# A change to a kernel

A Trainium2 kernel in Tile for eight cores. Each change is traced through the code before it is run; then its result is given, and at the end why.

## The inputs

From the reference program:

~~~python
D_MODEL = 2048
BATCH = 1
SEQ = 256
DEPTH = 1
HEAD_DIM = 128
N_ATT_HEADS = D_MODEL // (2 * HEAD_DIM)
N_RET_HEADS = D_MODEL // (2 * HEAD_DIM)
D_ATT = N_ATT_HEADS * HEAD_DIM
D_RET = N_RET_HEADS * HEAD_DIM
D_MIX = D_ATT + D_RET
D_IN_PROJ = 3 * D_ATT + 4 * D_RET
DILATED_PATTERNS = ((128, 1), (512, 4), (2048, 16))
RET_CHUNK = 128
D_FF = -(-(8 * D_MODEL) // (3 * 256)) * 256
EPS = 1e-6
kernel_name = 'hybrid_dilated_attn_retention_block'
_drawn_inputs = setup_float32
def setup_float32(seed: int = 0) -> dict:
    key = jax.random.key(0)
    ks = jax.random.split(key, 16)
    f32 = jnp.float32
    nrm = lambda k, shape, scale: jax.random.normal(k, shape, f32) * scale
    gain = lambda k, shape: 1.0 + 0.01 * jax.random.normal(k, shape, f32)
    base = np.log(-np.log(1.0 - 2.0 ** (-5.0 - np.arange(N_RET_HEADS)))).astype(np.float32)
    base = jnp.asarray(base)[None, :]
    return {
        'x': jax.random.normal(ks[0], (BATCH, SEQ, D_MODEL), f32),
        'norm_mix_w': gain(ks[1], (DEPTH, D_MODEL)),
        'w_in': nrm(ks[2], (DEPTH, D_MODEL, D_IN_PROJ), D_MODEL ** -0.5),
        'ret_decay_fwd': base + 0.05 * jax.random.normal(ks[3], (DEPTH, N_RET_HEADS), f32),
        'ret_decay_bwd': base + 0.05 * jax.random.normal(ks[4], (DEPTH, N_RET_HEADS), f32),
        'ret_norm_w': gain(ks[5], (DEPTH, D_RET)),
        'w_out': nrm(ks[6], (DEPTH, D_MIX, D_MODEL), D_MIX ** -0.5),
        'norm_ffn_w': gain(ks[7], (DEPTH, D_MODEL)),
        'w_gate': nrm(ks[8], (DEPTH, D_MODEL, D_FF), D_MODEL ** -0.5),
        'w_up': nrm(ks[9], (DEPTH, D_MODEL, D_FF), D_MODEL ** -0.5),
        'w_down': nrm(ks[10], (DEPTH, D_FF, D_MODEL), D_FF ** -0.5),
        'norm_final_w': gain(ks[11], (D_MODEL,)),
    }
def setup_float32(seed=0):
    import zlib
    import numpy as np
    out = dict(_drawn_inputs(seed))
    spreads = {}
    factors = {'norm_mix_w': 5.845, 'ret_norm_w': 8.0, 'norm_ffn_w': 8.0, 'norm_final_w': 5.812}
    for name, (base, spread) in spreads.items():
        noise = np.random.default_rng([zlib.crc32(name.encode()), seed]).standard_normal(out[name].shape)
        drawn = base * np.exp(spread * noise) if base else spread * noise
        out[name] = __import__('jax').numpy.asarray(drawn.astype(out[name].dtype))
    for name, factor in factors.items():
        out[name] = (out[name] * factor).astype(out[name].dtype)
    return out
def setup_inputs():
    return {k: jnp.asarray(v).astype(jnp.bfloat16) for k, v in setup_float32(0).items()}
~~~

## The kernel

This version passes the check below.

~~~python
import numpy as np
from concourse import bass, mybir
ACT = mybir.ActivationFunctionType
ALU = mybir.AluOpType
AX = mybir.AxisListType
BF = mybir.dt.bfloat16
F32 = mybir.dt.float32
E = mybir.EngineType
CORES = ("core_a", "core_b", "hbm")
EPS = 1e-6
GROUPS = [list(range(8))]
def input_shard_spec():
    return {
        "w_out": (None, None, CORES),
        "w_gate": (None, None, CORES),
        "w_up": (None, None, CORES),
        "w_down": (None, None, CORES),
    }
def kernel(tc, ins, outs):
    nc = tc.nc
    sync = mybir.DependencyInfo(mybir.DependencyClass.Sync, mybir.DependencyReason.DATA)
    def after(inst, first):
        tc.add_manual_dep(inst.ins, first.ins.name, sync, reason="pace")
    pos = np.arange(128)[:, None, None] + 128 * np.arange(2)[None, :, None]
    ad = np.abs(np.arange(256)[None, None, :] - pos)
    count = (ad <= 64).astype(np.float32) + (ad % 4 == 0) + (ad % 16 == 0)
    lncount = np.where(count > 0, np.log(np.maximum(count, 1)), -30000.0).astype(np.float16)
    d_lnc = nc.inline_tensor(lncount, name="k_lncount")
    roles = np.zeros((8, 9), np.float32)
    for r in range(8):
        att = 1.0 - r % 2
        ret = 1.0 - att
        h = 2 * (r // 2)
        roles[r] = [-(2.0 ** -(h + 1)), -(2.0 ** -(h + 2)), att, ret, -att, -30000.0 * ret, ret / 128.0, ret * EPS, -1.0 if att else -0.5]
    d_roles = nc.inline_tensor(roles, name="k_roles")
    with tc.sbuf_pool(name="sb", bufs=1) as sb, tc.psum_pool(name="ps", bufs=1) as ps:
        def T(shape, dt, name, tag=None, bufs=None):
            return sb.tile(shape, dt, name=name, tag=tag or name, bufs=bufs or 1)
        def P(bank, shape=(128, 512), dt=F32):
            return ps.tile(list(shape), dt, name=f"bank{bank}", tag=f"bank{bank}")
        mix_all = [T([128, 8, 256], BF, f"mix_all{c}") for c in range(2)]
        h_all = [T([128, 8, 256], BF, f"h_all{c}") for c in range(2)]
        ss_all = T([128, 8, 2], F32, "ss_all")
        act_all = [T([128, 8, 256], BF, f"act_all{b}") for b in range(5)]
        actm_all = T([64, 8, 256], BF, "actm_all")
        fin_all = [T([128, 8, 129], F32, f"fin_all{t}") for t in range(2)]
        shared = [*mix_all, *h_all, ss_all, *act_all, actm_all, *fin_all]
        with tc.collective(replica_groups=GROUPS, shared_outs=[s[:] for s in shared], sems=16) as cc, tc.manual_schedule(engines={E.PE, E.Activation, E.DVE, E.SP}):
            nsem = [0]
            def gather(dst, src, pattern="R p f -> S p R f"):
                s = cc.sems[nsem[0]]
                nsem[0] += 1
                inc = cc.remote_dma_broadcast_einops(dst, src, remote_sem=s, repeat=pattern)
                cc.wait_inc(s, inc, acquire=[dst])
            x = ins["x"][0]
            vecs = T([20, 128], BF, "vecs")
            xt = [T([128, 2048], BF, f"x{t}") for t in range(2)]
            def load_x(q_, t, hf):
                q_.dma_start(out=xt[t][:, hf * 1024:(hf + 1) * 1024], in_=x[t * 128:(t + 1) * 128, hf * 1024:(hf + 1) * 1024])
            load_x(nc.sync, 0, 0)
            load_x(nc.sync, 1, 0)
            nc.scalar.dma_start(out=vecs[0:16, :], in_=ins["norm_mix_w"][0].rearrange("(k p) -> k p", p=128))
            ones = T([128, 256], BF, "ones")
            nc.vector.memset(ones[:], 1.0)
            mhalf = T([128, 2], F32, "mhalf")
            nc.vector.memset(mhalf[:], -0.5)
            pid = nc.sync.partition_id()
            pair = (pid // 2) * 2
            pid_a = nc.scalar.partition_id()
            pair_a = (pid_a // 2) * 2
            dec = T([1, 4], BF, "dec")
            row = T([1, 13], F32, "row")
            nc.scalar.dma_start(out=row[:, 4:13], in_=d_roles[bass.ds(pid_a, 1), :])
            nc.scalar.dma_start(out=dec[:, 0:2], in_=ins["ret_decay_fwd"][:, bass.ds(pair_a, 2)])
            nc.scalar.dma_start(out=dec[:, 2:4], in_=ins["ret_decay_bwd"][:, bass.ds(pair_a, 2)])
            nc.scalar.dma_start(out=vecs[16:18, :], in_=ins["norm_ffn_w"][0, bass.ds(pid_a * 256, 256)].rearrange("(k p) -> k p", p=128))
            nc.scalar.dma_start(out=vecs[18:20, :], in_=ins["ret_norm_w"][0, bass.ds(pair_a * 128, 256)].rearrange("(k p) -> k p", p=128))
            warm = T([128, 2], F32, "warm")
            nc.scalar.activation(out=warm[:], in_=mhalf[:], func=ACT.Exp)
            w_in = ins["w_in"][0].rearrange("(k p) c -> p k c", p=128)
            col0 = (pid % 2) * 3072 + pair * 128
            win = {}
            def load_w(ty, kh):
                w = T([128, 8, 256], BF, f"win{ty}{kh}")
                nc.sync.dma_start(out=w[:], in_=w_in[:, kh * 8:(kh + 1) * 8, bass.ds(col0 + ty * 1024, 256)])
                win[ty, kh] = w
            load_w(0, 0)
            load_x(nc.sync, 0, 1)
            load_x(nc.sync, 1, 1)
            load_w(1, 0)
            load_w(0, 1)
            load_w(1, 1)
            lnc_t = T([128, 512], mybir.dt.float16, "lnc_t")
            nc.sync.dma_start(out=lnc_t[:], in_=d_lnc[:, :, :].rearrange("p t f -> p (t f)"))
            for ty in (2, 3):
                for kh in range(2):
                    load_w(ty, kh)
            def W(ty, k):
                return win[ty, k // 8][:, k % 8]
            xo = T([128, 2, 256], BF, "xo")
            nc.sync.dma_start(out=xo[:], in_=x[:, bass.ds(pid * 256, 256)].rearrange("(t p) c -> p t c", p=128))
            wout = T([128, 8, 2, 256], BF, "wout")
            wo_v = ins["w_out"][0].rearrange("(k h p) c -> p k h c", p=128, h=2)
            for hh in range(2):
                nc.sync.dma_start(out=wout[:, :, hh], in_=wo_v[:, :, hh])
            ident = T([128, 128], BF, "ident")
            nc.gpsimd.memset(ident[:], 0.0)
            nc.gpsimd.affine_select(out=ident[:], in_=ident[:], compare_op=ALU.not_equal, fill=1.0, base=0, pattern=[[-1, 128]], channel_multiplier=1)
            dist = T([128, 512], F32, "dist")
            nc.gpsimd.iota(dist[:].rearrange("p (t f) -> p t f", t=2), pattern=[[-128, 2], [1, 256]], base=0, channel_multiplier=-1, allow_small_or_imprecise_dtypes=True)
            onesf = T([128, 128], F32, "onesf")
            nc.vector.memset(onesf[:], 1.0)
            identf = T([128, 128], F32, "identf")
            nc.vector.tensor_copy(out=identf[:], in_=ident[:])
            def rsqrt(out, ss, n, w):
                nc.vector.tensor_scalar(out=out, in0=ss, scalar1=1.0 / n, scalar2=EPS, op0=ALU.mult, op1=ALU.add)
                nc.gpsimd.tensor_tensor(out=out, in0=out, in1=mhalf[:, 0:w], op=ALU.pow)
            def diag(col, name):
                dg = T([128, 2, 128], F32, "dg" + name, "dg")
                for t in range(2):
                    nc.vector.tensor_scalar(out=dg[:, t], in0=identf[:], scalar1=col[:, t:t + 1], scalar2=None, op0=ALU.mult)
                return dg
            def spread(bank, dg, name):
                p = P(bank, (128, 256))
                nc.tensor.matmul(p[:], lhsT=onesf[:], rhs=dg[:].rearrange("p t f -> p (t f)"), start=True, stop=True)
                o = T([128, 256], F32, "spread" + name)
                nc.scalar.activation(out=o[:], in_=p[:], func=ACT.Copy)
                return o
            def keep_warm(bank, n):
                p = P(bank, (128, 256))
                for i in range(n):
                    nc.tensor.matmul(p[:], lhsT=ones[:, 0:128], rhs=ones[:], start=True, stop=True)
            keep_warm(7, 6)
            pd = T([128, 512], F32, "pd")
            nd = T([128, 512], F32, "nd")
            nc.vector.tensor_scalar(out=pd[:], in0=dist[:], scalar1=0.0, scalar2=None, op0=ALU.max)
            nc.vector.tensor_scalar(out=nd[:], in0=dist[:], scalar1=-1.0, scalar2=0.0, op0=ALU.mult, op1=ALU.max)
            nc.vector.tensor_tensor(out=dist[:], in0=pd[:], in1=nd[:], op=ALU.add)
            pv = P(6, (128, 32), BF)
            nc.tensor.transpose(pv[:, 0:16], vecs[0:16, :], ident[0:16, 0:16])
            wcol = T([128, 20], F32, "wcol")
            nc.vector.tensor_copy(out=wcol[:, 0:16], in_=pv[:, 0:16])
            ss4 = T([128, 2, 2], F32, "ss4")
            junk = T([128, 1024], BF, "junk", "decay0")
            nT = [T([128, 4, 256], BF, f"nT{g}") for g in range(4)]
            def turn_x(pt, t, hf):
                for g in range(2):
                    for kk in range(4):
                        k = hf * 8 + g * 4 + kk
                        nc.tensor.transpose(pt[g][:, kk, t * 128:(t + 1) * 128], xt[t][:, k * 128:(k + 1) * 128], ident[:])
            def square(t, hf):
                nc.scalar.activation(out=junk[:], in_=xt[t][:, hf * 1024:(hf + 1) * 1024], func=ACT.Square, accum_out=ss4[:, t, hf:hf + 1])
            def scale_v(g, p, k0, k1):
                nc.vector.tensor_tensor(out=nT[g][:, k0:k1], in0=p[:, k0:k1], in1=wcol[:, g * 4 + k0:g * 4 + k1].unsqueeze(2).to_broadcast([128, k1 - k0, 256]), op=ALU.mult)
            def scale_s(g, p, k0, k1):
                for kk in range(k0, k1):
                    nc.scalar.activation(out=nT[g][:, kk], in_=p[:, kk], func=ACT.Copy, scale=wcol[:, g * 4 + kk:g * 4 + kk + 1])
            def proj_T(bank, ty, hh, k0=0, k1=16, dst=None):
                dst = dst or P(bank, (128, 256))
                for k in range(k0, k1):
                    nc.tensor.matmul(dst[:], lhsT=W(ty, k)[:, hh * 128:(hh + 1) * 128], rhs=nT[k // 4][:, k % 4], start=(k == 0), stop=(k == 15))
                return dst
            def proj_V(bank, t, k0=0, k1=16, dst=None):
                dst = dst or P(bank, (128, 256))
                for k in range(k0, k1):
                    nc.tensor.matmul(dst[:], lhsT=nT[k // 4][:, k % 4, t * 128:(t + 1) * 128], rhs=W(2, k), start=(k == 0), stop=(k == 15))
                return dst
            bias = [T([128, 512], F32, f"bias{h}") for h in range(2)]
            decay = [T([128, 512], F32, f"decay{h}") for h in range(2)]
            sc = 128.0 ** -0.5
            q = T([128, 2, 256], BF, "q")
            kt_ = T([128, 2, 256], BF, "k")
            def table_b(h):
                nc.gpsimd.tensor_scalar(out=bias[h][:], in0=dist[:], scalar1=cst[:, 4 + h:5 + h], scalar2=None, op0=ALU.mult)
                nc.gpsimd.tensor_tensor(out=bias[h][:], in0=bias[h][:], in1=lnc_t[:], op=ALU.add)
            def table_d(h):
                nc.vector.tensor_scalar(out=decay[h][:], in0=nd[:], scalar1=cst[:, h:h + 1], scalar2=None, op0=ALU.mult)
                nc.vector.scalar_tensor_tensor(out=decay[h][:], in0=pd[:], scalar=cst[:, 2 + h:3 + h], in1=decay[h][:], op0=ALU.mult, op1=ALU.add)
                nc.scalar.activation(out=decay[h][:], in_=decay[h][:], func=ACT.Exp)
            def evac(dst, src, s):
                nc.vector.scalar_tensor_tensor(out=dst, in0=src[:], scalar=s, in1=rb[:], op0=ALU.mult, op1=ALU.mult)
            pt0 = [P(b, (128, 4, 256), BF) for b in (0, 1)]
            turn_x(pt0, 0, 0)
            turn_x(pt0, 1, 0)
            nc.scalar.activation(out=row[:, 0:4], in_=dec[:], func=ACT.Exp)
            scale_v(0, pt0[0], 0, 4)
            scale_s(1, pt0[1], 0, 4)
            keep_warm(7, 5)
            square(0, 0)
            square(1, 0)
            pq = [proj_T(2, 0, 0, 0, 8)]
            nc.vector.tensor_scalar(out=row[:, 0:4], in0=row[:, 0:4], scalar1=-1.0, scalar2=None, op0=ALU.mult)
            pvb = P(5, (128, 32), BF)
            nc.tensor.transpose(pvb[:, 0:20], vecs[:], ident[0:20, 0:20])
            nc.vector.tensor_copy(out=wcol[:, 16:20], in_=pvb[:, 16:20])
            p_row = P(0, (128, 16))
            nc.tensor.matmul(p_row[:, 0:13], lhsT=onesf[0:1, :], rhs=row[:], start=True, stop=True)
            cst = T([128, 13], F32, "cst")
            nc.vector.tensor_copy(out=cst[:], in_=p_row[:, 0:13])
            is_a, is_r, neg_a, off, r128, reps = (cst[:, 6 + i:7 + i] for i in range(6))
            pq.append(proj_T(3, 0, 1, 0, 8))
            pt1 = [P(b, (128, 4, 256), BF) for b in (6, 7)]
            turn_x(pt1, 0, 1)
            turn_x(pt1, 1, 1)
            square(0, 1)
            square(1, 1)
            table_d(0)
            scale_v(2, pt1[0], 0, 4)
            scale_v(3, pt1[1], 0, 4)
            pk = [proj_T(4, 1, 0, 0, 8)]
            pk.append(proj_T(5, 1, 1, 0, 8))
            rstd = T([128, 2], F32, "rstd")
            nc.vector.tensor_tensor(out=rstd[:], in0=ss4[:, :, 0], in1=ss4[:, :, 1], op=ALU.add)
            rsqrt(rstd[:], rstd[:], 2048, 2)
            table_b(0)
            table_b(1)
            nc.vector.tensor_scalar(out=wcol[:, 18:20], in0=wcol[:, 18:20], scalar1=is_r, scalar2=0.5, op0=ALU.mult, op1=ALU.mult)
            nc.vector.tensor_scalar(out=wcol[:, 18:20], in0=wcol[:, 18:20], scalar1=is_a, scalar2=None, op0=ALU.add)
            proj_T(None, 0, 0, 8, 16, pq[0])
            dgx = diag(rstd, "x")
            proj_T(None, 0, 1, 8, 12, pq[1])
            rb = spread(1, dgx, "x")
            proj_T(None, 0, 1, 12, 16, pq[1])
            table_d(1)
            evac(q[:, 0], pq[0], sc)
            evac(q[:, 1], pq[1], sc)
            proj_T(None, 1, 0, 8, 16, pk[0])
            evac(kt_[:, 0], pk[0], 1.0)
            proj_T(None, 1, 1, 8, 14, pk[1])
            def scores(h):
                p = P(h, (128, 2, 256))
                for t in range(2):
                    nc.tensor.matmul(p[:, t], lhsT=q[:, h, t * 128:(t + 1) * 128], rhs=kt_[:, h], start=(t == 0), stop=True, skip_group_check=True)
                return p
            mx = T([128, 2, 2], F32, "mx")
            den = T([128, 2, 2], F32, "den")
            ex, mm, pp = [], [], []
            def soft(h, p):
                lgt = T([128, 2, 256], F32, f"lgt{h}", "gu", 2)
                e = T([128, 2, 256], BF, f"e{h}")
                for t in range(2):
                    nc.vector.tensor_tensor_reduce(out=lgt[:, t], in0=p[:, t], in1=bias[h][:, t * 256:(t + 1) * 256], scale=1.0, scalar=-3.0e38, op0=ALU.add, op1=ALU.max, accum_out=mx[:, h, t:t + 1])
                nc.vector.tensor_scalar(out=mx[:, h], in0=mx[:, h], scalar1=neg_a, scalar2=off, op0=ALU.mult, op1=ALU.add)
                for t in range(2):
                    nc.scalar.activation(out=e[:, t], in_=lgt[:, t], func=ACT.Exp, scale=is_a, bias=mx[:, h, t:t + 1], accum_out=den[:, h, t:t + 1])
                m = T([128, 2, 256], BF, f"m{h}", "mfree", 2)
                nc.vector.scalar_tensor_tensor(out=m[:], in0=p[:], scalar=is_r, in1=decay[h][:].rearrange("p (t f) -> p t f", t=2), op0=ALU.mult, op1=ALU.mult)
                ex.append(e)
                mm.append(m)
            def probs(h):
                w = T([128, 2, 256], BF, f"p{h}")
                nc.vector.tensor_tensor(out=w[:], in0=ex[h][:], in1=mm[h][:], op=ALU.add)
                nc.vector.tensor_scalar(out=den[:, h], in0=den[:, h], scalar1=reps, scalar2=None, op0=ALU.add)
                pp.append(w)
            def turn(h, bank):
                p = P(bank, (128, 2, 256), BF)
                for t in range(2):
                    for kt in range(2):
                        nc.tensor.transpose(p[:, kt, t * 128:(t + 1) * 128], pp[h][:, t, kt * 128:(kt + 1) * 128], ident[:])
                o = T([128, 2, 256], BF, f"pT{h}")
                nc.scalar.activation(out=o[:], in_=p[:], func=ACT.Copy)
                return o
            s0 = scores(0)
            proj_T(None, 1, 1, 14, 16, pk[1])
            evac(kt_[:, 1], pk[1], 1.0)
            soft(0, s0)
            vv = T([128, 2, 256], BF, "v")
            half = proj_V(6, 0, 0, 6)
            s1 = scores(1)
            soft(1, s1)
            probs(0)
            pv0 = proj_V(6, 0, 6, 16, half)
            half = proj_V(7, 1, 0, 4)
            pT = [turn(0, 2)]
            nc.scalar.activation(out=vv[:, 0], in_=pv0[:], func=ACT.Copy, scale=rstd[:, 0:1])
            probs(1)
            half = proj_V(7, 1, 4, 12, half)
            pT.append(turn(1, 3))
            pv1 = proj_V(7, 1, 12, 16, half)
            nc.scalar.activation(out=vv[:, 1], in_=pv1[:], func=ACT.Copy, scale=rstd[:, 1:2])
            half = proj_T(0, 3, 0, 0, 5)
            ssr = T([128, 2, 2], F32, "ssr")
            zz = T([128, 2, 2], F32, "zz")
            def outs_(h, bank):
                p = P(bank, (128, 2, 128))
                for t in range(2):
                    for kt in range(2):
                        nc.tensor.matmul(p[:, t], lhsT=pT[h][:, kt, t * 128:(t + 1) * 128], rhs=vv[:, kt, h * 128:(h + 1) * 128], start=(t == 0 and kt == 0), stop=(kt == 1), skip_group_check=True)
                sq = T([128, 128], BF, "sq")
                for t in range(2):
                    nc.scalar.activation(out=sq[:], in_=p[:, t], func=ACT.Square, accum_out=ssr[:, h, t:t + 1])
                nc.vector.scalar_tensor_tensor(out=zz[:, h], in0=ssr[:, h], scalar=r128, in1=den[:, h], op0=ALU.mult, op1=ALU.add)
                nc.gpsimd.tensor_tensor(out=zz[:, h], in0=zz[:, h], in1=cst[:, 12:13].to_broadcast([128, 2]), op=ALU.pow)
                return p
            def norm(h, p):
                o = T([128, 2, 128], F32, f"orn{h}")
                for t in range(2):
                    nc.vector.tensor_scalar(out=o[:, t], in0=p[:, t], scalar1=zz[:, h, t:t + 1], scalar2=None, op0=ALU.mult)
                return o
            def back(h, bank, o):
                p = P(bank, (128, 256))
                for t in range(2):
                    nc.tensor.transpose(p[:, t * 128:(t + 1) * 128], o[:, t], identf[:])
                u = T([128, 256], F32, f"u{h}")
                nc.scalar.activation(out=u[:], in_=p[:], func=ACT.Copy, scale=wcol[:, 18 + h:19 + h])
                return u
            gs, th = [], []
            def gate(h, p):
                g = T([128, 256], F32, f"gs{h}")
                t = T([128, 256], F32, f"th{h}")
                nc.vector.scalar_tensor_tensor(out=g[:], in0=p[:], scalar=is_r, in1=rb[:], op0=ALU.mult, op1=ALU.mult)
                nc.scalar.activation(out=t[:], in_=g[:], func=ACT.Tanh, scale=0.5)
                gs.append(g)
                th.append(t)
            def mixed(h, u):
                m = T([128, 256], BF, f"mix{h}")
                nc.vector.scalar_tensor_tensor(out=gs[h][:], in0=gs[h][:], scalar=is_a, in1=u[:], op0=ALU.add, op1=ALU.mult)
                last = nc.vector.scalar_tensor_tensor(out=m[:], in0=th[h][:], scalar=1.0, in1=gs[h][:], op0=ALU.add, op1=ALU.mult)
                gather(mix_all[h][:], m[:])
                return last
            po0 = outs_(0, 4)
            po1 = outs_(1, 5)
            pg0 = proj_T(0, 3, 0, 5, 16, half)
            o0 = norm(0, po0)
            gate(0, pg0)
            half = proj_T(1, 3, 1, 0, 4)
            u0 = back(0, 6, o0)
            o1 = norm(1, po1)
            half = proj_T(1, 3, 1, 4, 10, half)
            u1 = back(1, 7, o1)
            mixed(0, u0)
            pg1 = proj_T(1, 3, 1, 10, 16, half)
            gate(1, pg1)
            gate_a = mixed(1, u1)
            nc.scalar.activation(out=warm[:], in_=rstd[:], func=ACT.Silu)
            p_h = [P(2, (128, 256)), P(3, (128, 256))]
            for c in range(2):
                for t in range(2):
                    nc.tensor.matmul(p_h[c][:, t * 128:(t + 1) * 128], lhsT=xo[:, t, c * 128:(c + 1) * 128], rhs=ident[:], start=(t == 0), stop=False, skip_group_check=True)
            keep_warm(6, 14)
            for hh in range(2):
                for c in range(2):
                    for r in range(8):
                        k = r // 2 + 4 * (r % 2)
                        nc.tensor.matmul(p_h[c][:], lhsT=wout[:, k, hh, c * 128:(c + 1) * 128], rhs=mix_all[hh][:, r], start=False, stop=(hh == 1 and r == 7), skip_group_check=True)
            hb = T([128, 2, 256], BF, "hb")
            hw = [T([128, 256], BF, f"hw{c}") for c in range(2)]
            hsq = T([128, 2, 256], BF, "hsq", "mfree", 2)
            for c in range(2):
                gate_h = nc.vector.tensor_scalar(out=hw[c][:], in0=p_h[c][:], scalar1=wcol[:, 16 + c:17 + c], scalar2=None, op0=ALU.mult)
                gather(h_all[c][:], hw[c][:])
                nc.scalar.activation(out=hsq[:, c], in_=p_h[c][:], func=ACT.Square)
            for c in range(2):
                nc.scalar.activation(out=hb[:, c], in_=p_h[c][:], func=ACT.Copy)
            p_ss = P(4, (128, 2))
            for t in range(2):
                for c in range(2):
                    nc.tensor.matmul(p_ss[:, t:t + 1], lhsT=hsq[:, c, t * 128:(t + 1) * 128], rhs=ones[:, 0:1], start=(c == 0 and t == 0), stop=(c == 1), skip_group_check=True)
            ssh = T([128, 2], F32, "ssh")
            nc.vector.tensor_copy(out=ssh[:], in_=p_ss[:])
            gather(ss_all[:], ssh[:])
            recent = []
            def load(out, in_, gate=None):
                d = nc.sync.dma_start(out=out, in_=in_)
                if gate is not None:
                    after(d, gate)
                if len(recent) >= 3:
                    after(d, recent[-3])
                recent.append(d)
            wgu = [[None] * 8 for _ in range(2)]
            wmid = [[None] * 8 for _ in range(2)]
            wg_v = ins["w_gate"][0].rearrange("(r c p) f -> p c r f", p=128, c=2)
            wu_v = ins["w_up"][0].rearrange("(r c p) f -> p c r f", p=128, c=2)
            wpair = {}
            for c in range(2):
                for r in range(0, 8, 2):
                    w = T([128, 2, 2, 704], BF, f"wgu{c}_{r}")
                    g = None if (c, r) < (0, 4) else gate_a if (c, r) == (0, 4) else gate_h
                    load(w[:, :, 0, :], wg_v[:, c, r:r + 2, :], g)
                    load(w[:, :, 1, :], wu_v[:, c, r:r + 2, :], g)
                    wpair[c, r] = w
                    wgu[c][r] = w[:, 0]
                    wgu[c][r + 1] = w[:, 1]
            wdm = T([64, 8, 256], BF, "wdm", "win00")
            wd_v = ins["w_down"][0].rearrange("(r f) c -> r f c", r=8)
            load(wdm[:], wd_v[:, 640:704, :].rearrange("r p c -> p r c"))
            wd = []
            for b in range(5):
                w = T([128, 8, 256], BF, f"wd{b}", f"win{('01', '10', '11', '20', '21')[b]}")
                load(w[:], wd_v[:, b * 128:(b + 1) * 128, :].rearrange("r p c -> p r c"))
                wd.append(w)
            wfin = T([128, 256], BF, "wfin")
            load(wfin[:], ins["norm_final_w"][bass.ds(pid * 256, 256)].partition_broadcast(128))
            pg = [P(b, (128, 2, 256)) for b in (0, 1, 5, 6, 7)]
            pm = P(4, (128, 256))
            def mid(c, r):
                m = T([128, 2, 128], BF, f"wmid{c}_{r}")
                nc.vector.tensor_copy(out=m[:].rearrange("p r (j f) -> p r j f", j=2), in_=wpair[c, r][:, :, :, 640:704])
                wmid[c][r] = m[:, 0]
                wmid[c][r + 1] = m[:, 1]
            def block(b, c, r):
                first, last = (c == 0 and r == 0), (c == 1 and r == 7)
                w = wgu[c][r]
                rhs = h_all[c][:, r]
                if b == 5:
                    nc.tensor.matmul(pm[:], lhsT=wmid[c][r], rhs=rhs, start=first, stop=last, skip_group_check=True)
                else:
                    for j in range(2):
                        nc.tensor.matmul(pg[b][:, j], lhsT=w[:, j, b * 128:(b + 1) * 128], rhs=rhs, start=(first and j == 0), stop=last, skip_group_check=True)
            keep_warm(6, 10)
            KB = 10
            for i in range(KB):
                c, r = divmod(i, 8)
                if r % 2 == 0:
                    mid(c, r)
                for b in range(6):
                    block(b, c, r)
            sst = T([128, 2], F32, "sst")
            rh = T([128, 2], F32, "rh")
            nc.vector.reduce_sum(out=sst[:], in_=ss_all[:].rearrange("p r t -> p t r"), axis=AX.X)
            rsqrt(rh[:], sst[:], 2048, 2)
            r2 = spread(2, diag(rh, "h"), "h")
            for r in range(KB - 8, 8, 2):
                mid(1, r)
            for b in (5, 0, 1, 2, 3, 4):
                for r in range(KB - 8, 8):
                    block(b, 1, r)
                if b == 5:
                    gu = T([64, 2, 256], F32, "gum")
                    nc.vector.tensor_tensor(out=gu[:, 0], in0=pm[0:64], in1=r2[0:64], op=ALU.mult)
                    nc.vector.tensor_tensor(out=gu[:, 1], in0=pm[64:128], in1=r2[64:128], op=ALU.mult)
                else:
                    gu = T([128, 2, 256], F32, f"gu{b}", "gu", 2)
                    nc.vector.tensor_tensor(out=gu[:], in0=pg[b][:], in1=r2[:].unsqueeze(1).to_broadcast([128, 2, 256]), op=ALU.mult)
                ab = T([64 if b == 5 else 128, 256], BF, f"ab{b}", "ab" if b < 5 else "abm", 3 if b < 5 else 1)
                nc.scalar.activation(out=gu[:, 0], in_=gu[:, 0], func=ACT.Silu)
                nc.vector.tensor_tensor(out=ab[:], in0=gu[:, 0], in1=gu[:, 1], op=ALU.mult)
                gather((actm_all if b == 5 else act_all[b])[:], ab[:])
            py = [P(3, (128, 256)), P(2, (128, 256))]
            def down(t, blocks):
                tk = slice(t * 128, (t + 1) * 128)
                for b in blocks:
                    if b == 5:
                        for c in range(2):
                            nc.tensor.matmul(py[t][:, c * 128:(c + 1) * 128], lhsT=hb[:, c, tk], rhs=ident[:], start=(c == 0), stop=False, skip_group_check=True)
                    for r in range(8):
                        lhs, rhs = (actm_all, wdm) if b == 5 else (act_all[b], wd[b])
                        nc.tensor.matmul(py[t][:], lhsT=lhs[:, r, tk], rhs=rhs[:, r], start=False, stop=(b == 4 and r == 7), skip_group_check=True)
            def send(t):
                pay = T([128, 129], F32, f"pay{t}")
                j3 = T([128, 256], BF, f"j3{t}")
                nc.scalar.activation(out=j3[:], in_=py[t][:], func=ACT.Square, accum_out=pay[:, 128:129])
                nc.vector.tensor_tensor(out=pay[:, 0:128].bitcast(BF), in0=py[t][:], in1=wfin[:], op=ALU.mult)
                gather(fin_all[t][:], pay[:])
            def finish(t):
                tk = slice(t * 128, (t + 1) * 128)
                st = T([128, 1], F32, f"st{t}")
                nc.vector.reduce_sum(out=st[:], in_=fin_all[t][:, :, 128], axis=AX.X)
                rsqrt(st[:], st[:], 2048, 1)
                o = T([128, 8, 256], BF, f"o{t}", f"x{t}")
                fy = fin_all[t][:, :, 0:128].bitcast(BF)
                for i, (a, b, q_) in enumerate(((0, 3, nc.sync), (6, 8, nc.scalar), (3, 6, nc.sync))):
                    if i == 1:
                        nc.scalar.activation(out=o[:, a:b], in_=fy[:, a:b], func=ACT.Copy, scale=st[:])
                    else:
                        nc.vector.tensor_scalar(out=o[:, a:b], in0=fy[:, a:b], scalar1=st[:], scalar2=None, op0=ALU.mult)
                    q_.dma_start(out=outs[0][0, tk, a * 256:b * 256], in_=o[:, a:b].rearrange("p r c -> p (r c)"))
            down(0, (5, 0, 1))
            down(1, (5, 0, 1))
            down(0, (2, 3, 4))
            send(0)
            down(1, (2, 3, 4))
            send(1)
            finish(0)
            finish(1)
~~~

## The check

Each version is built for the chip and then run in the instruction-level simulator with its race detector on. The run must end, and the outputs must be finite and agree with the reference within bounds. A version can fail by a data race, a semaphore race, a deadlock, NaN or inf, wrong values, a read of memory that it has not written, or a refusal by the build. The simulator fills memory that was never written with NaN and refuses most reads of bytes that still belong to an earlier tile. Tile gives a tile its slot at its first write; tiles of one tag take their slots in the order in which the code first writes them, while other ready work may be reordered; a deadlock over slots is found when the kernel is built.

## Change 1, to the kernel above

~~~diff
--- before.py
+++ after.py
@@ -21,6 +21,8 @@
     sync = mybir.DependencyInfo(mybir.DependencyClass.Sync, mybir.DependencyReason.DATA)
     def after(inst, first):
         tc.add_manual_dep(inst.ins, first.ins.name, sync, reason="pace")
+    def apart(inst, other):
+        tc.declare_no_dep(inst.ins, other.ins, reason="both only read the bank")
     pos = np.arange(128)[:, None, None] + 128 * np.arange(2)[None, :, None]
     ad = np.abs(np.arange(256)[None, None, :] - pos)
     count = (ad <= 64).astype(np.float32) + (ad % 4 == 0) + (ad % 16 == 0)
@@ -58,12 +60,15 @@
             def load_x(q_, t, hf):
                 q_.dma_start(out=xt[t][:, hf * 1024:(hf + 1) * 1024], in_=x[t * 128:(t + 1) * 128, hf * 1024:(hf + 1) * 1024])
             load_x(nc.sync, 0, 0)
-            load_x(nc.sync, 1, 0)
+            load_x(nc.scalar, 1, 0)
             nc.scalar.dma_start(out=vecs[0:16, :], in_=ins["norm_mix_w"][0].rearrange("(k p) -> k p", p=128))
+            load_x(nc.scalar, 0, 1)
             ones = T([128, 256], BF, "ones")
             nc.vector.memset(ones[:], 1.0)
             mhalf = T([128, 2], F32, "mhalf")
             nc.vector.memset(mhalf[:], -0.5)
+            warm = T([128, 2], F32, "warm")
+            nc.scalar.activation(out=warm[:], in_=mhalf[:], func=ACT.Exp)
             pid = nc.sync.partition_id()
             pair = (pid // 2) * 2
             pid_a = nc.scalar.partition_id()
@@ -75,8 +80,6 @@
             nc.scalar.dma_start(out=dec[:, 2:4], in_=ins["ret_decay_bwd"][:, bass.ds(pair_a, 2)])
             nc.scalar.dma_start(out=vecs[16:18, :], in_=ins["norm_ffn_w"][0, bass.ds(pid_a * 256, 256)].rearrange("(k p) -> k p", p=128))
             nc.scalar.dma_start(out=vecs[18:20, :], in_=ins["ret_norm_w"][0, bass.ds(pair_a * 128, 256)].rearrange("(k p) -> k p", p=128))
-            warm = T([128, 2], F32, "warm")
-            nc.scalar.activation(out=warm[:], in_=mhalf[:], func=ACT.Exp)
             w_in = ins["w_in"][0].rearrange("(k p) c -> p k c", p=128)
             col0 = (pid % 2) * 3072 + pair * 128
             win = {}
@@ -85,7 +88,6 @@
                 nc.sync.dma_start(out=w[:], in_=w_in[:, kh * 8:(kh + 1) * 8, bass.ds(col0 + ty * 1024, 256)])
                 win[ty, kh] = w
             load_w(0, 0)
-            load_x(nc.sync, 0, 1)
             load_x(nc.sync, 1, 1)
             load_w(1, 0)
             load_w(0, 1)
@@ -130,7 +132,7 @@
                 p = P(bank, (128, 256))
                 for i in range(n):
                     nc.tensor.matmul(p[:], lhsT=ones[:, 0:128], rhs=ones[:], start=True, stop=True)
-            keep_warm(7, 6)
+            keep_warm(7, 11)
             pd = T([128, 512], F32, "pd")
             nd = T([128, 512], F32, "nd")
             nc.vector.tensor_scalar(out=pd[:], in0=dist[:], scalar1=0.0, scalar2=None, op0=ALU.max)
@@ -141,7 +143,7 @@
             wcol = T([128, 20], F32, "wcol")
             nc.vector.tensor_copy(out=wcol[:, 0:16], in_=pv[:, 0:16])
             ss4 = T([128, 2, 2], F32, "ss4")
-            junk = T([128, 1024], BF, "junk", "decay0")
+            junk = T([128, 1024], BF, "junk", "wgu1_6")
             nT = [T([128, 4, 256], BF, f"nT{g}") for g in range(4)]
             def turn_x(pt, t, hf):
                 for g in range(2):
@@ -151,20 +153,17 @@
             def square(t, hf):
                 nc.scalar.activation(out=junk[:], in_=xt[t][:, hf * 1024:(hf + 1) * 1024], func=ACT.Square, accum_out=ss4[:, t, hf:hf + 1])
             def scale_v(g, p, k0, k1):
-                nc.vector.tensor_tensor(out=nT[g][:, k0:k1], in0=p[:, k0:k1], in1=wcol[:, g * 4 + k0:g * 4 + k1].unsqueeze(2).to_broadcast([128, k1 - k0, 256]), op=ALU.mult)
+                return nc.vector.tensor_tensor(out=nT[g][:, k0:k1], in0=p[:, k0:k1], in1=wcol[:, g * 4 + k0:g * 4 + k1].unsqueeze(2).to_broadcast([128, k1 - k0, 256]), op=ALU.mult)
             def scale_s(g, p, k0, k1):
-                for kk in range(k0, k1):
-                    nc.scalar.activation(out=nT[g][:, kk], in_=p[:, kk], func=ACT.Copy, scale=wcol[:, g * 4 + kk:g * 4 + kk + 1])
+                return [nc.scalar.activation(out=nT[g][:, kk], in_=p[:, kk], func=ACT.Copy, scale=wcol[:, g * 4 + kk:g * 4 + kk + 1]) for kk in range(k0, k1)]
             def proj_T(bank, ty, hh, k0=0, k1=16, dst=None):
                 dst = dst or P(bank, (128, 256))
                 for k in range(k0, k1):
                     nc.tensor.matmul(dst[:], lhsT=W(ty, k)[:, hh * 128:(hh + 1) * 128], rhs=nT[k // 4][:, k % 4], start=(k == 0), stop=(k == 15))
                 return dst
-            def proj_V(bank, t, k0=0, k1=16, dst=None):
-                dst = dst or P(bank, (128, 256))
-                for k in range(k0, k1):
-                    nc.tensor.matmul(dst[:], lhsT=nT[k // 4][:, k % 4, t * 128:(t + 1) * 128], rhs=W(2, k), start=(k == 0), stop=(k == 15))
-                return dst
+            def proj_V(dst, hh, t):
+                for k in range(16):
+                    nc.tensor.matmul(dst[:, t], lhsT=nT[k // 4][:, k % 4, t * 128:(t + 1) * 128], rhs=W(2, k)[:, hh * 128:(hh + 1) * 128], start=(t == 0 and k == 0), stop=(k == 15), skip_group_check=True)
             bias = [T([128, 512], F32, f"bias{h}") for h in range(2)]
             decay = [T([128, 512], F32, f"decay{h}") for h in range(2)]
             sc = 128.0 ** -0.5
@@ -182,12 +181,17 @@
             pt0 = [P(b, (128, 4, 256), BF) for b in (0, 1)]
             turn_x(pt0, 0, 0)
             turn_x(pt0, 1, 0)
+            square(0, 0)
+            scale_v(0, pt0[0], 0, 4)
+            dv = scale_v(1, pt0[1], 0, 2)
+            for i in scale_s(1, pt0[1], 2, 4):
+                apart(i, dv)
+            pt1 = [P(b, (128, 4, 256), BF) for b in (6, 7)]
+            turn_x(pt1, 0, 1)
+            keep_warm(3, 3)
+            square(1, 0)
             nc.scalar.activation(out=row[:, 0:4], in_=dec[:], func=ACT.Exp)
-            scale_v(0, pt0[0], 0, 4)
-            scale_s(1, pt0[1], 0, 4)
-            keep_warm(7, 5)
-            square(0, 0)
-            square(1, 0)
+            square(0, 1)
             pq = [proj_T(2, 0, 0, 0, 8)]
             nc.vector.tensor_scalar(out=row[:, 0:4], in0=row[:, 0:4], scalar1=-1.0, scalar2=None, op0=ALU.mult)
             pvb = P(5, (128, 32), BF)
@@ -199,12 +203,8 @@
             nc.vector.tensor_copy(out=cst[:], in_=p_row[:, 0:13])
             is_a, is_r, neg_a, off, r128, reps = (cst[:, 6 + i:7 + i] for i in range(6))
             pq.append(proj_T(3, 0, 1, 0, 8))
-            pt1 = [P(b, (128, 4, 256), BF) for b in (6, 7)]
-            turn_x(pt1, 0, 1)
             turn_x(pt1, 1, 1)
-            square(0, 1)
             square(1, 1)
-            table_d(0)
             scale_v(2, pt1[0], 0, 4)
             scale_v(3, pt1[1], 0, 4)
             pk = [proj_T(4, 1, 0, 0, 8)]
@@ -214,16 +214,16 @@
             rsqrt(rstd[:], rstd[:], 2048, 2)
             table_b(0)
             table_b(1)
+            proj_T(None, 0, 0, 8, 16, pq[0])
+            dgx = diag(rstd, "x")
+            rb = spread(1, dgx, "x")
+            proj_T(None, 0, 1, 8, 16, pq[1])
+            table_d(0)
+            evac(q[:, 0], pq[0], sc)
+            table_d(1)
+            evac(q[:, 1], pq[1], sc)
             nc.vector.tensor_scalar(out=wcol[:, 18:20], in0=wcol[:, 18:20], scalar1=is_r, scalar2=0.5, op0=ALU.mult, op1=ALU.mult)
             nc.vector.tensor_scalar(out=wcol[:, 18:20], in0=wcol[:, 18:20], scalar1=is_a, scalar2=None, op0=ALU.add)
-            proj_T(None, 0, 0, 8, 16, pq[0])
-            dgx = diag(rstd, "x")
-            proj_T(None, 0, 1, 8, 12, pq[1])
-            rb = spread(1, dgx, "x")
-            proj_T(None, 0, 1, 12, 16, pq[1])
-            table_d(1)
-            evac(q[:, 0], pq[0], sc)
-            evac(q[:, 1], pq[1], sc)
             proj_T(None, 1, 0, 8, 16, pk[0])
             evac(kt_[:, 0], pk[0], 1.0)
             proj_T(None, 1, 1, 8, 14, pk[1])
@@ -260,89 +260,95 @@
                 o = T([128, 2, 256], BF, f"pT{h}")
                 nc.scalar.activation(out=o[:], in_=p[:], func=ACT.Copy)
                 return o
-            s0 = scores(0)
-            proj_T(None, 1, 1, 14, 16, pk[1])
-            evac(kt_[:, 1], pk[1], 1.0)
-            soft(0, s0)
-            vv = T([128, 2, 256], BF, "v")
-            half = proj_V(6, 0, 0, 6)
-            s1 = scores(1)
-            soft(1, s1)
-            probs(0)
-            pv0 = proj_V(6, 0, 6, 16, half)
-            half = proj_V(7, 1, 0, 4)
-            pT = [turn(0, 2)]
-            nc.scalar.activation(out=vv[:, 0], in_=pv0[:], func=ACT.Copy, scale=rstd[:, 0:1])
-            probs(1)
-            half = proj_V(7, 1, 4, 12, half)
-            pT.append(turn(1, 3))
-            pv1 = proj_V(7, 1, 12, 16, half)
-            nc.scalar.activation(out=vv[:, 1], in_=pv1[:], func=ACT.Copy, scale=rstd[:, 1:2])
-            half = proj_T(0, 3, 0, 0, 5)
+            vv = [T([128, 2, 128], BF, f"v{h}") for h in range(2)]
             ssr = T([128, 2, 2], F32, "ssr")
             zz = T([128, 2, 2], F32, "zz")
+            def values(h, p):
+                for t in range(2):
+                    nc.scalar.activation(out=vv[h][:, t], in_=p[:, t], func=ACT.Copy, scale=rstd[:, t:t + 1])
             def outs_(h, bank):
                 p = P(bank, (128, 2, 128))
                 for t in range(2):
                     for kt in range(2):
-                        nc.tensor.matmul(p[:, t], lhsT=pT[h][:, kt, t * 128:(t + 1) * 128], rhs=vv[:, kt, h * 128:(h + 1) * 128], start=(t == 0 and kt == 0), stop=(kt == 1), skip_group_check=True)
-                sq = T([128, 128], BF, "sq")
-                for t in range(2):
-                    nc.scalar.activation(out=sq[:], in_=p[:, t], func=ACT.Square, accum_out=ssr[:, h, t:t + 1])
+                        nc.tensor.matmul(p[:, t], lhsT=pT[h][:, kt, t * 128:(t + 1) * 128], rhs=vv[h][:, kt], start=(t == 0 and kt == 0), stop=(kt == 1), skip_group_check=True)
+                sq = [T([128, 128], BF, f"sq{t}") for t in range(2)]
+                for t in range(2):
+                    nc.scalar.activation(out=sq[t][:], in_=p[:, t], func=ACT.Square, accum_out=ssr[:, h, t:t + 1])
                 nc.vector.scalar_tensor_tensor(out=zz[:, h], in0=ssr[:, h], scalar=r128, in1=den[:, h], op0=ALU.mult, op1=ALU.add)
                 nc.gpsimd.tensor_tensor(out=zz[:, h], in0=zz[:, h], in1=cst[:, 12:13].to_broadcast([128, 2]), op=ALU.pow)
                 return p
             def norm(h, p):
                 o = T([128, 2, 128], F32, f"orn{h}")
-                for t in range(2):
-                    nc.vector.tensor_scalar(out=o[:, t], in0=p[:, t], scalar1=zz[:, h, t:t + 1], scalar2=None, op0=ALU.mult)
+                a = nc.scalar.activation(out=o[:, 0], in_=p[:, 0], func=ACT.Copy, scale=zz[:, h, 0:1])
+                b = nc.vector.tensor_scalar(out=o[:, 1], in0=p[:, 1], scalar1=zz[:, h, 1:2], scalar2=None, op0=ALU.mult)
+                apart(b, a)
                 return o
-            def back(h, bank, o):
+            def back(bank, o):
                 p = P(bank, (128, 256))
                 for t in range(2):
                     nc.tensor.transpose(p[:, t * 128:(t + 1) * 128], o[:, t], identf[:])
-                u = T([128, 256], F32, f"u{h}")
-                nc.scalar.activation(out=u[:], in_=p[:], func=ACT.Copy, scale=wcol[:, 18 + h:19 + h])
-                return u
-            gs, th = [], []
+                return p
+            gt = []
             def gate(h, p):
                 g = T([128, 256], F32, f"gs{h}")
+                w = T([128, 256], F32, f"gw{h}")
                 t = T([128, 256], F32, f"th{h}")
                 nc.vector.scalar_tensor_tensor(out=g[:], in0=p[:], scalar=is_r, in1=rb[:], op0=ALU.mult, op1=ALU.mult)
                 nc.scalar.activation(out=t[:], in_=g[:], func=ACT.Tanh, scale=0.5)
-                gs.append(g)
-                th.append(t)
-            def mixed(h, u):
+                nc.vector.tensor_scalar(out=w[:], in0=g[:], scalar1=is_a, scalar2=wcol[:, 18 + h:19 + h], op0=ALU.add, op1=ALU.mult)
+                nc.vector.scalar_tensor_tensor(out=t[:], in0=t[:], scalar=1.0, in1=w[:], op0=ALU.add, op1=ALU.mult)
+                gt.append(t)
+            def mixed(h, p):
                 m = T([128, 256], BF, f"mix{h}")
-                nc.vector.scalar_tensor_tensor(out=gs[h][:], in0=gs[h][:], scalar=is_a, in1=u[:], op0=ALU.add, op1=ALU.mult)
-                last = nc.vector.scalar_tensor_tensor(out=m[:], in0=th[h][:], scalar=1.0, in1=gs[h][:], op0=ALU.add, op1=ALU.mult)
+                last = nc.vector.tensor_tensor(out=m[:], in0=p[:], in1=gt[h][:], op=ALU.mult)
                 gather(mix_all[h][:], m[:])
                 return last
+            s0 = scores(0)
+            proj_T(None, 1, 1, 14, 16, pk[1])
+            evac(kt_[:, 1], pk[1], 1.0)
+            soft(0, s0)
+            v0 = P(6, (128, 2, 128))
+            proj_V(v0, 0, 0)
+            s1 = scores(1)
+            soft(1, s1)
+            probs(0)
+            probs(1)
+            proj_V(v0, 0, 1)
+            values(0, v0)
+            pg0 = proj_T(7, 3, 0, 0, 8)
+            pT = [turn(0, 2)]
+            proj_T(None, 3, 0, 8, 16, pg0)
+            gate(0, pg0)
             po0 = outs_(0, 4)
-            po1 = outs_(1, 5)
-            pg0 = proj_T(0, 3, 0, 5, 16, half)
+            v1 = P(5, (128, 2, 128))
+            proj_V(v1, 1, 0)
+            pT.append(turn(1, 2))
             o0 = norm(0, po0)
-            gate(0, pg0)
-            half = proj_T(1, 3, 1, 0, 4)
-            u0 = back(0, 6, o0)
+            proj_V(v1, 1, 1)
+            pb0 = back(3, o0)
+            mixed(0, pb0)
+            values(1, v1)
+            pg1 = proj_T(0, 3, 1, 0, 5)
+            po1 = outs_(1, 6)
+            proj_T(None, 3, 1, 5, 16, pg1)
+            gate(1, pg1)
             o1 = norm(1, po1)
-            half = proj_T(1, 3, 1, 4, 10, half)
-            u1 = back(1, 7, o1)
-            mixed(0, u0)
-            pg1 = proj_T(1, 3, 1, 10, 16, half)
-            gate(1, pg1)
-            gate_a = mixed(1, u1)
+            pb1 = back(7, o1)
+            gate_a = mixed(1, pb1)
             nc.scalar.activation(out=warm[:], in_=rstd[:], func=ACT.Silu)
             p_h = [P(2, (128, 256)), P(3, (128, 256))]
+            def out_proj(hh, c):
+                for r in range(8):
+                    k = r // 2 + 4 * (r % 2)
+                    nc.tensor.matmul(p_h[c][:], lhsT=wout[:, k, hh, c * 128:(c + 1) * 128], rhs=mix_all[hh][:, r], start=False, stop=(hh == 1 and r == 7), skip_group_check=True)
             for c in range(2):
                 for t in range(2):
                     nc.tensor.matmul(p_h[c][:, t * 128:(t + 1) * 128], lhsT=xo[:, t, c * 128:(c + 1) * 128], rhs=ident[:], start=(t == 0), stop=False, skip_group_check=True)
-            keep_warm(6, 14)
-            for hh in range(2):
-                for c in range(2):
-                    for r in range(8):
-                        k = r // 2 + 4 * (r % 2)
-                        nc.tensor.matmul(p_h[c][:], lhsT=wout[:, k, hh, c * 128:(c + 1) * 128], rhs=mix_all[hh][:, r], start=False, stop=(hh == 1 and r == 7), skip_group_check=True)
+                out_proj(0, c)
+            keep_warm(5, 7)
+            for c in range(2):
+                out_proj(1, c)
+            keep_warm(5, 12)
             hb = T([128, 2, 256], BF, "hb")
             hw = [T([128, 256], BF, f"hw{c}") for c in range(2)]
             hsq = T([128, 2, 256], BF, "hsq", "mfree", 2)
@@ -352,13 +358,14 @@
                 nc.scalar.activation(out=hsq[:, c], in_=p_h[c][:], func=ACT.Square)
             for c in range(2):
                 nc.scalar.activation(out=hb[:, c], in_=p_h[c][:], func=ACT.Copy)
-            p_ss = P(4, (128, 2))
-            for t in range(2):
-                for c in range(2):
-                    nc.tensor.matmul(p_ss[:, t:t + 1], lhsT=hsq[:, c, t * 128:(t + 1) * 128], rhs=ones[:, 0:1], start=(c == 0 and t == 0), stop=(c == 1), skip_group_check=True)
-            ssh = T([128, 2], F32, "ssh")
-            nc.vector.tensor_copy(out=ssh[:], in_=p_ss[:])
-            gather(ss_all[:], ssh[:])
+            def stats():
+                p_ss = P(2, (128, 2))
+                for t in range(2):
+                    for c in range(2):
+                        nc.tensor.matmul(p_ss[:, t:t + 1], lhsT=hsq[:, c, t * 128:(t + 1) * 128], rhs=ones[:, 0:1], start=(c == 0 and t == 0), stop=(c == 1), skip_group_check=True)
+                ssh = T([128, 2], F32, "ssh")
+                nc.vector.tensor_copy(out=ssh[:], in_=p_ss[:])
+                gather(ss_all[:], ssh[:])
             recent = []
             def load(out, in_, gate=None):
                 d = nc.sync.dma_start(out=out, in_=in_)
@@ -407,7 +414,6 @@
                 else:
                     for j in range(2):
                         nc.tensor.matmul(pg[b][:, j], lhsT=w[:, j, b * 128:(b + 1) * 128], rhs=rhs, start=(first and j == 0), stop=last, skip_group_check=True)
-            keep_warm(6, 10)
             KB = 10
             for i in range(KB):
                 c, r = divmod(i, 8)
@@ -415,6 +421,8 @@
                     mid(c, r)
                 for b in range(6):
                     block(b, c, r)
+                if i == 1:
+                    stats()
             sst = T([128, 2], F32, "sst")
             rh = T([128, 2], F32, "rh")
             nc.vector.reduce_sum(out=sst[:], in_=ss_all[:].rearrange("p r t -> p t r"), axis=AX.X)
@@ -449,14 +457,14 @@
             def send(t):
                 pay = T([128, 129], F32, f"pay{t}")
                 j3 = T([128, 256], BF, f"j3{t}")
-                nc.scalar.activation(out=j3[:], in_=py[t][:], func=ACT.Square, accum_out=pay[:, 128:129])
-                nc.vector.tensor_tensor(out=pay[:, 0:128].bitcast(BF), in0=py[t][:], in1=wfin[:], op=ALU.mult)
+                a = nc.scalar.activation(out=j3[:], in_=py[t][:], func=ACT.Square, scale=2048.0 ** -0.5, accum_out=pay[:, 128:129])
+                b = nc.vector.tensor_tensor(out=pay[:, 0:128].bitcast(BF), in0=py[t][:], in1=wfin[:], op=ALU.mult)
                 gather(fin_all[t][:], pay[:])
             def finish(t):
                 tk = slice(t * 128, (t + 1) * 128)
                 st = T([128, 1], F32, f"st{t}")
                 nc.vector.reduce_sum(out=st[:], in_=fin_all[t][:, :, 128], axis=AX.X)
-                rsqrt(st[:], st[:], 2048, 1)
+                nc.vector.tensor_scalar(out=st[:], in0=st[:], scalar1=EPS, scalar2=-0.5, op0=ALU.add, op1=ALU.pow)
                 o = T([128, 8, 256], BF, f"o{t}", f"x{t}")
                 fy = fin_all[t][:, :, 0:128].bitcast(BF)
                 for i, (a, b, q_) in enumerate(((0, 3, nc.sync), (6, 8, nc.scalar), (3, 6, nc.sync))):
~~~

### Trace

1. Hunks in order.
 - `apart` is new and calls `tc.declare_no_dep`.
 - Two x loads move to the scalar queue, and `warm` moves up.
 - `keep_warm(7, 11)` replaces 6. `junk` moves from tag `decay0` to `wgu1_6`.
 - `scale_v`/`scale_s` return instructions. `proj_V` is per head, into `dst[:, t]`.
 - The prologue is reordered: banks 0, 1, 6, 7, 3, and `apart` on bank 1. `spread(1)`, `table_d` and the `wcol[:, 18:20]` scaling move.
 - Middle: `vv[h]`, `sq0`/`sq1`, `norm` split over ACT and DVE with `apart`, `back` returning PSUM, `gw{h}` replacing `u{h}`, new banks 2 to 7.
 - `out_proj` is reordered and `keep_warm` uses bank 5. `stats()` moves to i == 1 on bank 2.
 - `send` squares with a scale; `finish` uses `pow` on DVE.

2. Early loads and `warm`. `mhalf` is memset above the moved Exp. Each x half is loaded once: (0,0) and (1,1) on sync, (1,0) and (0,1) on scalar. The first readers, `turn_x` and `square`, come later and depend on the same tiles, so every byte has a writer.

3. `junk` under `wgu1_6`. It takes 1024 × 2 = 2048 bytes, and the weight tile takes 2 × 2 × 704 × 2 = 5632. All four `square` calls precede the first `load` into `wgu1_6`, which therefore takes the slot after `junk` is released. `decay[0]` now has its own tag alone.

4. Space. The `u` pair (2048) is replaced by the `gw` pair (2048); `vv` remains 1024; a second `sq` adds 256.
 - Shared: 16384 + 64 + 20480 + 4096 + 8256 = 49280.
 - Inputs, w_in, wout, constants, tables and nT bring it to 128304, less tiny tiles of about 176.
 - Attention tiles through `th` and `mix`, `hb`, `hw`: 27136, giving about 155264.
 - `wgu` 45056, `wmid` 4096, `wfin` 512, `gum` 2048, `ab` 2048, `pay` 1088, `j3` 1024: about 211136.
 - Tiny tiles at 32-byte rounding: 672, so 211808 against about 208 KiB. It fits by about 1 KiB.

5. Bank turnover. Does any tile start on a bank before its predecessor's last reader in the code?
 - Bank 6: `pv` copied, `pt1[0]` scaled, `v0` read by `values(0, v0)`, then `po1`.
 - Bank 7: warm, `pt1[1]`, `pg0` read by `gate(0, pg0)`, then `pb1`.
 - Bank 3: warm, `pq[1]` evacuated, `pb0` read by `mixed(0, pb0)`, then `p_h[1]`.
 - Bank 5: `pvb`, `pk[1]`, `v1`, then warm. Bank 0: `pt0[0]`, `p_row`, `s0`, `pg1`. Bank 4: `pk[0]`, `po0`, `pm`.
 - Bank 2: `pq[0]`, both `turn` outputs, `p_h[0]`, `p_ss`, the spread, `py[1]`.
 Each last reader precedes the next first write in program order, so no slot cycle appears on PE, ACT or DVE.

6. `proj_V` accumulation. For t=0, k=0 `start` is true; k=1..15 accumulate in columns 0..127. For t=1, k=0 `start` is false. The Trainium skill's PSUM page says a first matmul clears the bits of the whole bank and a later one overwrites where they are clear, so columns 128..255 are first overwritten, then summed. Between the two calls the other matmuls go to banks 1 and 2, so nothing disturbs bank 6.

7. Gate algebra. `w = (g + is_a) * wcol`, `t = (tanh + 1) * w`, `m = p * t`. On an attention core g = 0 and wcol = 1, giving m = p. On a retention core wcol carries 0.5 × weight, giving the old product. The moved `wcol` scaling still precedes `gate`, and `mixed` has only one PSUM input. Values agree.

8. `stats` and its semaphore. The ring index is taken at the call: mix 0, 1; h 2, 3; ss 4; then six act and two fin, 13 of 16, the same on every core. `hsq` is written before the loop, and `reduce_sum` of `ss_all` follows it. The `load` calls now ahead of the gather wait only on `gate_a`, `gate_h`, earlier loads and released tiles, none of which needs ss.

9. Tail. Square with scale 2048^-0.5 yields y²/2048; the sum plus EPS to the power -0.5 equals the old rsqrt. Both scalars are immediates. Whether DVE takes `pow` the Trainium skill does not say, and no printed line refuses it. In `send`, `a` and `b` are only names: no `apart` call follows, so their order on the bank stays.

10. `apart(i, dv)`. `pt0[1]` is (128, 4, 256) bf16: 4 × 256 × 2 = 2048 bytes, exactly bank 1. `dv` reads columns 0..1 on DVE; `scale_s(1, pt0[1], 2, 4)` reads columns 2..3 on ACT, all 128 partitions. The writes go to disjoint parts of `nT[1]`. Is there another order between them? ACT has `square(0, 0)` ahead, 1024 elements; DVE has `scale_v(0, ...)`, 4 × 256 = 1024 elements. Neither waits on the other. The only edge would be the bank dependency that `declare_no_dep` removes, so two similar-length predecessors release both readers at about the same time.

11. Is read against read harmless, as the reason string says? The Trainium skill's PSUM page says no: two engines on one bank and quadrant at once collide, with ScalarE read against VectorE read included and disjoint columns no protection. The hardware does not arbitrate. This access is therefore an unordered bank conflict.

12. `norm` repeats it. `a` reads `p[:, 0]` on ACT, `b` reads `p[:, 1]` on DVE, both in bank 4 (then bank 6), both released by the same `zz`. `apart(b, a)` removes their edge, so they start nearly together twice more.

13. Weighing. Steps 2 to 9 show no wrong value, lost byte or cycle. The fault met first is the unordered ACT and DVE reading of bank 1 in the prologue, followed by the `norm` pairs. The doubt is whether the detector counts two reads of a bank; the check names bank conflicts under races. The forecast is a PSUM bank conflict at `scale_s` against `dv`.

Verdict before the run: it fails with a data race (chance of passing: 42 in 100).

### Result

The version failed with a data race.

~~~text
concourse.bass_interp.WorkerRaceCondition: Worker process crashed during simulation: 1 (exit code 1), 2 (exit code 1), 3 (exit code 1), 4 (exit code 1), 5 (exit code 1), 6 (exit code 1), 7 (exit code 1), 8 (exit code 1)
Worker 1 raised bass_rust.PsumBankConflict: PSUM bank conflict (core 0): DVE READ(bank1_211) and the earlier Activation READ(bank1_211) both use PSUM bank 3, partitions 0-31, and nothing orders them: the earlier instruction is Activation instruction #12 and engine DVE is only synchronized with Activation instructions through #0. Two engines may not access one 2048-byte PSUM bank within the same 32-partition quadrant at the same time, reads included and whether or not their bytes overlap (here partitions 0-127 on Activation and 0-127 on DVE): the bank is one single-ported RAM per partition and  [cut]
Prior Instruction I-232 : ACT Activation out=[dt.bfloat16@nT1_201_set+768:[[1024, 128], [1, 256]]] in=[dt.bfloat16@bank1_211_set+768:[[1024, 128], [1, 256]], 0, dt.float32@wcol_196_set+7:[[20, 128], [1, 1]], 0] func=ActivationFunctionType.Copy  update:S[Activation_88]++1 layer=timed_kernel
Current Instruction I-230 : DVE TensorTensor wait:S[PE_88]>=28 out=[dt.bfloat16@nT1_201_set:[[1024, 128], [1, 512]]] in=[dt.bfloat16@bank1_211_set:[[1024, 128], [1, 512]], dt.float32@wcol_196_set+4:[[20, 128], [1, 2], [0, 256]]] op=AluOpType.mult  update:S[DVE_88]++1 layer=timed_kernel
Prior Instruction Traceback:
File "kernel.py", line 187, in kernel
for i in scale_s(1, pt0[1], 2, 4):
File "kernel.py", line 158, in scale_s
return [nc.scala
~~~

## Trying a fix

Steps 10 and 11 found it: I-230 is `dv`, I-232 the `kk=3` copy of `scale_s`, both reading tile bank1_211 (PSUM bank 3 in the message). DVE knows Activation only through #0, not #12. Both `apart` uses must go, step 12's too, restoring Tile's edge.

~~~diff
--- before.py
+++ after.py
@@ -22,6 +22,4 @@
     def after(inst, first):
         tc.add_manual_dep(inst.ins, first.ins.name, sync, reason="pace")
-    def apart(inst, other):
-        tc.declare_no_dep(inst.ins, other.ins, reason="both only read the bank")
     pos = np.arange(128)[:, None, None] + 128 * np.arange(2)[None, :, None]
     ad = np.abs(np.arange(256)[None, None, :] - pos)
@@ -184,7 +182,6 @@
             square(0, 0)
             scale_v(0, pt0[0], 0, 4)
-            dv = scale_v(1, pt0[1], 0, 2)
-            for i in scale_s(1, pt0[1], 2, 4):
-                apart(i, dv)
+            scale_v(1, pt0[1], 0, 2)
+            scale_s(1, pt0[1], 2, 4)
             pt1 = [P(b, (128, 4, 256), BF) for b in (6, 7)]
             turn_x(pt1, 0, 1)
@@ -280,7 +277,6 @@
             def norm(h, p):
                 o = T([128, 2, 128], F32, f"orn{h}")
-                a = nc.scalar.activation(out=o[:, 0], in_=p[:, 0], func=ACT.Copy, scale=zz[:, h, 0:1])
-                b = nc.vector.tensor_scalar(out=o[:, 1], in0=p[:, 1], scalar1=zz[:, h, 1:2], scalar2=None, op0=ALU.mult)
-                apart(b, a)
+                nc.scalar.activation(out=o[:, 0], in_=p[:, 0], func=ACT.Copy, scale=zz[:, h, 0:1])
+                nc.vector.tensor_scalar(out=o[:, 1], in0=p[:, 1], scalar1=zz[:, h, 1:2], scalar2=None, op0=ALU.mult)
                 return o
             def back(bank, o):
~~~

Tile again puts a wait between the two engines' reads of one bank: Activation after DVE in the prologue, DVE after Activation in `norm`. Both edges follow code order, so no cycle arises, and no tile or byte is added. The failing version had already been built, which settles space and slots. What remains is a fault that the early stop hid, above all `pow` on DVE in `finish` or the regrouped accumulation; steps 6 to 9 support both. Chance of passing: 87 in 100.

The patched version stopped with an error in the simulator.

~~~text
concourse.bass_interp.WorkerFailure: Worker process crashed during simulation: 1 (exit code 1), 3 (exit code 1), 4 (exit code 1), 7 (exit code 1), 8 (exit code 1)
Worker 1 raised NotImplementedError: DVE TensorScalarPtr wait:S[DVE_88]>=84 out=[dt.float32@st0_1062_set:[[1, 128], [1, 1]]] in=[dt.float32@st0_1062_set:[[1, 128], [1, 1]], 0.000001, -0.5] op0=AluOpType.add reverse0=False op1=AluOpType.pow reverse1=False apply_transpose=False is_tensor_scalar_addr=False is_scalar_tensor_tensor=False is_tensor_tensor_scan=False negate_second_output=False  update:S[DVE_88]++1 layer=timed_kernel: pow has no VectorE implementation on trn2 (neuron-cc rejects it); use GpSimd
(The other workers' errors are in this exception's `raised`, and on stderr.)
~~~

### A second try, on top of the first

The first fault is gone: the run passes both former `apart` places and stops at a second fault that it hid. The message names a DVE `TensorScalarPtr` on `st0` with `op0` add of 0.000001 and `op1` pow of -0.5, and says that VectorE has no pow on trn2. That is the `tensor_scalar` that change 1 put into `finish` for `rsqrt(st[:], st[:], 2048, 1)`; `st1` would meet it next. No other DVE instruction printed uses `ALU.pow`: `rsqrt` and `outs_` issue it from `nc.gpsimd`. A repair must add EPS on DVE and take the power on GpSimd. `send` already squares with scale 2048^-0.5, so the sum arrives divided by 2048; restoring the old argument would divide twice. `rsqrt` with n = 1 multiplies by 1.0, adds EPS and uses `mhalf`.

~~~diff
--- before.py
+++ after.py
@@ -461,5 +461,5 @@
                 st = T([128, 1], F32, f"st{t}")
                 nc.vector.reduce_sum(out=st[:], in_=fin_all[t][:, :, 128], axis=AX.X)
-                nc.vector.tensor_scalar(out=st[:], in0=st[:], scalar1=EPS, scalar2=-0.5, op0=ALU.add, op1=ALU.pow)
+                rsqrt(st[:], st[:], 1, 1)
                 o = T([128, 8, 256], BF, f"o{t}", f"x{t}")
                 fy = fin_all[t][:, :, 0:128].bitcast(BF)
~~~

The helper has the two-instruction form that the original kernel used in `finish`, on the same tile and on SBUF operands only, and Tile orders GpSimd between the DVE add and the readers of `st`. The scaled square in `send` stays, and (sum / 2048 + EPS)^-0.5 is the same value. No tile is added. The run had reached the tail on core 0, so only the last scaling, the output stores and the comparison of values remain untested. Chance of passing: 94 in 100.

The patched version passed the check.

The run passed, which confirms the two edits together: no two-engine read stays unordered, and DVE issues no `pow`. No run tested the `norm` hunk alone. The patch cures both faults, keeps both splits, and gives up the overlap of the two engines' reads and the DVE `pow`. "Only the last scaling" is false: the receipt and sum for `fin_all[1]` in `finish(1)` also remained. The first try's "steps 6 to 9 support both" is false of the `pow`, which step 9 left open. The second try's "must add EPS on DVE" is too strict: only the power has to leave DVE. The patched version was not run on a chip.

## Why change 1 failed

The rule for the first fault stands in the message and on the Trainium skill's PSUM page: two engines may not use one bank × quadrant at once, reads included, whether or not their bytes overlap. Before the change only Activation read `pt0[1]`, and `norm` read its tile on DVE alone. The Activation squares of that tile in `outs_` came first, ordered through `zz`.

The rule for the second comes from the second message: on trn2 VectorE has no `pow`. Before the change `rsqrt` took the power on GpSimd.

The first fault could go wrong on a chip: the PSUM page measured ScalarE-read with VectorE-read collisions, which raise `PSUM_COLLISION` and mostly return wrong data.

The trace in hindsight. The forecast of the trace was right. Steps 10 and 11 decided it.

Step 1 is false in "new banks 2 to 7": `pg1 = proj_T(0, 3, 1, 0, 5)` also moves, to bank 0. Step 6 is false in "the other matmuls go to banks 1 and 2": between the two `v0` calls only `scores(1)` runs on PE, on bank 1; `turn(1, 2)` falls between the `v1` calls.

Step 4's bytes recount to 211808, and as simulation was reached, the build accepted the space.

Step 9 left the DVE `pow` open and went on. The build let it through, but the simulator refused it once the first fault was gone, so the version held a second fault that steps 9 and 13 did not forecast.

Step 13 is false in "the check names bank conflicts under races": the check as printed lists a data race and a semaphore race and does not mention banks. The result settles step 13's doubt about two reads.

Step 12's pairs in `norm` were not reached with `apart` in place; the patched version keeps the split and orders it. That those readers start nearly together is a guess. So is "at about the same time" in step 10: `square(0, 0)` needs only the load of its half of `xt[0]`, while `scale_v(0, pt0[0], 0, 4)` waits for transposes of both x tiles.

To carry over. When a change removes a dependency between a ScalarE and a VectorE instruction because both only read, check whether both operands lie in one PSUM bank and 32-partition quadrant. If they do, something else must order the two; disjoint columns do not make that safe. When it moves an operation to another engine, check that this engine has it: VectorE has no `pow` on trn2.
